# A change to a kernel

A Trainium2 kernel in Tile for eight cores. Each change is traced through the code before it is run; then its result is given, and at the end why.

## The inputs

From the reference program:

~~~python
D_MODEL = 2048
BATCH = 1
SEQ = 256
DEPTH = 1
GLA_HEADS = 4
GLA_KEY_DIM = D_MODEL // 2
GLA_VALUE_DIM = D_MODEL
GLA_HEAD_K = GLA_KEY_DIM // GLA_HEADS
GLA_HEAD_V = GLA_VALUE_DIM // GLA_HEADS
GK_RANK = 16
GATE_LOGIT_NORMALIZER = 16.0
CHUNK = 64
CONV_WIDTH = D_MODEL
CONV_K = 3
FFN_HIDDEN = ((8 * D_MODEL + 3 * 256 - 1) // (3 * 256)) * 256
EPS = 1e-6
IN_SPLITS = [
    GLA_KEY_DIM,
    GLA_KEY_DIM,
    GLA_VALUE_DIM,
    GLA_VALUE_DIM,
    GK_RANK,
    CONV_WIDTH,
    CONV_WIDTH,
    CONV_WIDTH,
    D_MODEL,
    D_MODEL,
]
IN_COLS = int(sum(IN_SPLITS))
SPLIT_IDX = [int(i) for i in np.cumsum(IN_SPLITS)[:-1]]
kernel_name = "hybrid_gla_shortconv_gated_merge"
_drawn_inputs = setup_float32
def setup_float32(seed: int = 0) -> dict:
    key = jax.random.key(0)
    ks = jax.random.split(key, 12)
    f32 = jnp.float32
    nrm = lambda k, shape, scale: jax.random.normal(k, shape, f32) * scale
    return {
        "x": nrm(ks[0], (BATCH, SEQ, D_MODEL), 1.0),
        "mix_norm_w": 1.0 + nrm(ks[1], (DEPTH, D_MODEL), 0.02),
        "w_in": nrm(ks[2], (DEPTH, D_MODEL, IN_COLS), D_MODEL ** -0.5),
        "w_gk_up": nrm(ks[3], (DEPTH, GK_RANK, GLA_KEY_DIM), GK_RANK ** -0.5),
        "b_gk_up": nrm(ks[4], (DEPTH, GLA_KEY_DIM), 0.1),
        "gla_norm_w": 1.0 + nrm(ks[5], (DEPTH, GLA_HEAD_V), 0.02),
        "conv_w": nrm(ks[6], (DEPTH, CONV_K, CONV_WIDTH), CONV_K ** -0.5),
        "w_out": nrm(ks[7], (DEPTH, D_MODEL, D_MODEL), D_MODEL ** -0.5),
        "ffn_norm_w": 1.0 + nrm(ks[8], (DEPTH, D_MODEL), 0.02),
        "w_gate_up": nrm(ks[9], (DEPTH, D_MODEL, 2 * FFN_HIDDEN), D_MODEL ** -0.5),
        "w_down": nrm(ks[10], (DEPTH, FFN_HIDDEN, D_MODEL), FFN_HIDDEN ** -0.5),
        "final_norm_w": 1.0 + nrm(ks[11], (D_MODEL,), 0.02),
    }
def setup_float32(seed=0):
    import zlib
    import numpy as np
    out = dict(_drawn_inputs(seed))
    spreads = {}
    factors = {'b_gk_up': 4.433, 'gla_norm_w': 8.0, 'ffn_norm_w': 4.424, 'final_norm_w': 2.909}
    for name, (base, spread) in spreads.items():
        noise = np.random.default_rng([zlib.crc32(name.encode()), seed]).standard_normal(out[name].shape)
        drawn = base * np.exp(spread * noise) if base else spread * noise
        out[name] = __import__('jax').numpy.asarray(drawn.astype(out[name].dtype))
    for name, factor in factors.items():
        out[name] = (out[name] * factor).astype(out[name].dtype)
    return out
def setup_inputs():
    return {k: jnp.asarray(v).astype(jnp.bfloat16) for k, v in setup_float32(0).items()}
~~~

## The kernel

This version passes the check below.

~~~python
import numpy as np
import concourse.bass as bass
from concourse import mybir
from concourse.libnrt import PhysicalAddress, get_dma_mask_from_physical, logical_to_physical_core_id
from concourse.masks import make_identity
BF = mybir.dt.bfloat16
F32 = mybir.dt.float32
AF = mybir.ActivationFunctionType
ALU = mybir.AluOpType
ET = mybir.EngineType
EPS = 1e-6
ALL8 = ("core_a", "core_b", "hbm")
def input_shard_spec():
    return {
        "b_gk_up": (None, ("core_a", "core_b")),
        "w_gk_up": (None, None, ("core_a", "core_b")),
        "conv_w": (None, None, ALL8),
        "ffn_norm_w": (None, ALL8),
        "gla_norm_w": (None, "hbm"),
        "final_norm_w": (ALL8,),
        "w_out": (None, None, ALL8),
        "w_down": (None, None, ALL8),
    }
def kernel(tc, ins, outs):
    nc = tc.nc
    out = outs[0]
    x, w_in, w_gu = ins["x"], ins["w_in"], ins["w_gate_up"]
    RG = [list(range(8))]
    mm, act, dve, pool_e, sp = nc.tensor.matmul, nc.scalar.activation, nc.vector, nc.gpsimd, nc.sync
    SYNC = mybir.DependencyInfo(mybir.DependencyClass.Sync, mybir.DependencyReason.DATA)
    sb_cm = tc.sbuf_pool(name="sb", bufs=1)
    ps_cm = tc.psum_pool(name="ps", bufs=1)
    with sb_cm as sb, ps_cm as ps:
        def T(shape, dt, name, tag=None):
            return sb.tile(shape, dt, name=name, tag=tag or name)
        def acc(shape, dt=F32, name="acc"):
            return ps.tile(shape, dt, name=name, tag="acc", bufs=5)
        def sm(shape, dt=F32, name="sm"):
            return ps.tile(shape, dt, name=name, tag="sm", bufs=3)
        scr = T([128, 2, 256], BF, "scr")
        ssr = T([128, 256], BF, "ssr")
        mr0 = T([128, 8, 2, 128], BF, "mr0")
        mr1 = [T([128, 8, 128], BF, f"mr1{b}") for b in range(2)]
        hr = T([128, 2, 2, 8, 128], BF, "hr")
        hsr = T([128, 256], BF, "hsr")
        ar = [T([128, 8, 256], BF, f"ar{c}") for c in range(6)]
        FW = (256, 192, 64)
        fr0 = T([128, 8, 136], F32, "fr0")
        fr1 = T([128, 8, 144], F32, "fr1")
        c1, c2 = 8 + FW[1] // 2, 8 + 128
        fr = [fr0[:, :, 0:129], fr1[:, :, 7:c1], fr1[:, :, c1:c2 + 1]]
        shared = [scr, ssr, mr0, *mr1, hr, hsr, *ar, fr0, fr1]
        NS = 16
        with tc.collective(replica_groups=RG, shared_outs=[s[0:64] if s is ar[5] else s[:] for s in shared], sems=NS) as cc, \
                tc.manual_schedule(engines={ET.PE, ET.Activation, ET.DVE, ET.SP, ET.Pool}):
            sems = list(cc.sems)
            def bcast(dst, src, pat):
                s = sems.pop(0)
                inc = cc.remote_dma_broadcast_einops(dst, src, remote_sem=s, repeat=pat)
                cc.wait_inc(s, inc, acquire=[dst])
            class Several:
                def __init__(self):
                    self.s, self.inc, self.dsts = sems.pop(0), 0, []
                def send(self, dst, src, pat):
                    self.inc += cc.remote_dma_broadcast_einops(dst, src, remote_sem=self.s, repeat=pat)
                    self.dsts.append(dst)
                def wait(self):
                    cc.wait_inc(self.s, self.inc, acquire=self.dsts)
            def sibling(dst, src):
                s = sems.pop(0)
                for arm in tc.SwitchCoreId([ET.Pool], n=256):
                    r = arm.logical % 8
                    to = logical_to_physical_core_id(arm.logical - r + (r ^ 1))
                    pa = PhysicalAddress.from_phys(to)
                    mask = get_dma_mask_from_physical(arm.pa.phys, to)
                    cc.remote_dma_fused([bass.RemoteDMATransfer(
                        dma_engine_mask=mask, srcs=[src], dsts=[bass.Dst(dst, rid=pa.rid, pnc=pa.pnc, write_sem=s.sem)])])
                cc.wait_inc(s, 16, acquire=[dst])
            warm = T([128, 256], BF, "warm")
            dve.memset(warm[:], 0.0)
            wps = acc([128, 256], F32, "wps")
            for i in range(12):
                mm(wps[:], lhsT=warm[:, 0:128], rhs=warm[:], start=True, stop=True)
            X = [T([128, 2048], BF, f"x{t}") for t in range(2)]
            xs = [[X[t][:, h * 1024:(h + 1) * 1024] for h in range(2)] for t in range(2)]
            crow = T([16, 128], BF, "crow")
            nc.scalar.dma_start(out=crow[:], in_=ins["mix_norm_w"][0, :].rearrange("(k p) -> k p", p=128))
            for h in range(2):
                for t in range(2):
                    (sp if h == 0 else nc.scalar).dma_start(out=xs[t][h], in_=x[0, t * 128:(t + 1) * 128, h * 1024:(h + 1) * 1024])
            nc.scalar.preload_act_table_set("natural_log_exp_and_others")
            pid = sp.partition_id()
            vpid = dve.partition_id()
            par = dve.snap(vpid % 2)
            opp = dve.snap(1 - vpid % 2)
            mycol = dve.snap(vpid * 256)
            qkcol = sp.snap((pid % 2) * 1024 + (pid // 2) * 256)
            chain = []
            def wload(dst, src, depth=3, paced=True):
                d = sp.dma_start(out=dst, in_=src)
                if paced:
                    if len(chain) >= depth:
                        tc.add_manual_dep(d.ins, chain[-depth], SYNC, reason="pace")
                    chain.append(d.ins.name)
                return d.ins
            held = {}
            def hold(key, ins_):
                held.setdefault(key, []).append(ins_)
            def release(key, after):
                for i_ in held.pop(key, []):
                    tc.add_manual_dep(i_, after.ins.name, SYNC, reason="hold")
            def kview(w, k0, k1, col):
                return w[0, k0 * 128:k1 * 128, col].rearrange("(k p) n -> p k n", p=128)
            def group(name, col0, n):
                tiles = []
                for i in range(2):
                    tl = T([128, 8, n], BF, f"{name}{i}")
                    wload(tl[:], kview(w_in, i * 8, (i + 1) * 8, bass.ds(pid * n + col0, n)))
                    tiles.append(tl)
                return lambda k, a=0, b=n: tiles[k // 8][:, k % 8, a:b]
            def group1(name, col0, n):
                tl = T([128, 16, n], BF, name)
                for i in range(2):
                    wload(tl[:, i * 8:i * 8 + 8, :], kview(w_in, i * 8, (i + 1) * 8, bass.ds(pid * n + col0, n)))
                return lambda k, a=0, b=n: tl[:, k, a:b]
            wqk = [T([128, 8, 256], BF, f"wqk{i}") for i in range(2)]
            for i in range(4):
                wload(wqk[i // 2][:, (i % 2) * 4:(i % 2) * 4 + 4, :], kview(w_in, i * 4, i * 4 + 4, bass.ds(qkcol, 256)), depth=6)
            def Wqk(k, a, b):
                return wqk[k // 8][:, k % 8, a:b]
            wv = [T([128, 8, 272], BF, f"wv{i}") for i in range(2)]
            for i in range(2):
                wload(wv[i][:, :, 256:272], kview(w_in, i * 8, i * 8 + 8, slice(6144, 6160)), paced=False)
                for j in range(2):
                    k0 = i * 8 + j * 4
                    wload(wv[i][:, j * 4:j * 4 + 4, 0:256], kview(w_in, k0, k0 + 4, bass.ds(pid * 256 + 2048, 256)), depth=6)
            pmf = T([128, 2], F32, "pmf")
            pm_np = np.zeros((8, 128, 2), np.float32)
            for r in range(8):
                for s in range(128):
                    if s % 16 < 2:
                        pm_np[r, s, 0] = float(r // 2 == s // 32)
                        pm_np[r, s, 1] = 1.0
            pm_d = nc.inline_tensor(pm_np)
            wload(pmf[:], pm_d[bass.ds(pid, 1), :, :].rearrange("a s n -> (a s) n"), paced=False)
            Wxc = group("wxc", 10256, 256)
            Wgc = group("wgc", 8208, 256)
            Wmb = group("wmb", 14352, 256)
            Wgb = group("wgb", 6160, 256)
            Wma = group1("wma", 12304, 256)
            Wg = group1("wg", 4096, 256)
            wo = [T([128, 8, 256], BF, f"wo{i}", tag=f"wv{i}") for i in range(2)]
            for i in range(2):
                wload(wo[i][:], kview(ins["w_out"], i * 8, i * 8 + 8, slice(0, 256)))
            gp0 = [T([128, 8, 384], BF, f"gp0{i}", tag=f"wxc{i}") for i in range(2)]
            up0 = [T([128, 8, 384], BF, f"up0{i}", tag=f"wgc{i}") for i in range(2)]
            for i in range(4):
                wload(gp0[i // 2][:, (i % 2) * 4:(i % 2) * 4 + 4, :],
                          kview(w_gu, i * 4, i * 4 + 4, bass.ds(pid * 704, 384)))
            for k0, k1, key in ((0, 2, None), (2, 4, "mg10"), (4, 6, "mg10"), (6, 8, "mg11"), (8, 12, "hr0"), (12, 16, "hr1")):
                d = wload(up0[k0 // 8][:, k0 % 8:k0 % 8 + k1 - k0, :],
                          kview(w_gu, k0, k1, bass.ds(pid * 704 + 5632, 384)), depth=4)
                if key:
                    hold(key, d)
            gu1 = [T([128, 8, 704], BF, f"gu1{i}", tag=["wma", "wg"][i]) for i in range(2)]
            for s_ in range(2):
                for i in range(2):
                    d = wload(gu1[i][:, :, s_ * 384:s_ * 384 + 320], kview(w_gu, i * 8, i * 8 + 8, bass.ds(pid * 704 + s_ * 5632 + 384, 320)))
                    if s_ == 0:
                        hold(["hr1", "hss"][i], d)
            wd = [T([128, 8 if c < 5 else 4, 256], BF, f"wd{c}", tag=["wqk0", "wqk1", "wmb0", "wmb1", "wgb0", "wgb1"][c]) for c in range(6)]
            wdv = ins["w_down"][0, :, :].rearrange("(r f) n -> f r n", r=8)
            for c in (0, 1, 5, 2, 3, 4):
                if c < 5:
                    wload(wd[c][:], wdv[c * 128:c * 128 + 128, :, :])
                else:
                    for b in range(2):
                        wload(wd[5][b * 64:b * 64 + 64, :, :], wdv[640:704, :, :].rearrange("f (a b) n -> b f a n", b=2)[b])
            fnw = ins["final_norm_w"]
            wfb = T([128, 256], BF, "wfb")
            wload(wfb[:], fnw[None, :].broadcast(0, 128) if hasattr(fnw[None, :], "broadcast") else fnw[None, :].to_broadcast([128, 256]))
            ident = T([128, 128], BF, "ident")
            make_identity(nc, ident[:])
            m01 = T([16, 1], F32, "m01")
            dve.tensor_scalar(m01[:], ident[0:16, 0:1], -1.0, None, op0=ALU.add)
            epsb = T([128, 1], F32, "epsb")
            pool_e.memset(epsb[:], EPS)
            crow2 = T([128, 128], BF, "crow2")
            wgk = T([128, 256], BF, "wgk")
            gkl = T([128, 2, 128], BF, "gkl")
            for z in (crow2, wgk, gkl):
                dve.memset(z[:], 0.0)
            ones = T([128, 128], BF, "ones")
            pool_e.memset(ones[:], 1.0)
            pool_e.dma_start(out=wgk[0:16, :], in_=ins["w_gk_up"][0, :, :])
            pool_e.dma_start(out=crow2[0:2, :], in_=ins["b_gk_up"][0, :].rearrange("(k p) -> k p", p=128))
            pool_e.dma_start(out=crow2[2:4, :], in_=ins["gla_norm_w"][0, :].rearrange("(k p) -> k p", p=128))
            pool_e.dma_start(out=crow2[4:10, :], in_=ins["conv_w"][0, :, :].rearrange("j (k p) -> (j k) p", p=128))
            pool_e.dma_start(out=crow2[10:12, :], in_=ins["ffn_norm_w"][0, :].rearrange("(k p) -> k p", p=128))
            zeros = T([128, 256], F32, "zeros")
            pool_e.memset(zeros[:], 0.0)
            cps = sm([128, 16], BF, "cps")
            nc.tensor.transpose(cps[:], crow[:, :], ident[0:16, 0:16])
            cw = T([128, 16], F32, "cw")
            dve.tensor_copy(cw[:], cps[:])
            pm = [T([128, 128], BF, f"pm{i}") for i in range(2)]
            xT = [T([128, 8, 256], BF, f"xT{h}") for h in range(2)]
            xTn = [T([128, 8, 256], BF, f"xTn{h}") for h in range(2)]
            ss = [[T([128, 1], F32, f"ss{t}{h}") for h in range(2)] for t in range(2)]
            junk = T([128, 1024], BF, "junk")
            junk2 = T([128, 1024], BF, "junk2")
            rs = [T([128, 1], F32, f"rs{t}") for t in range(2)]
            def rstd_of(dst, tmp, a, n):
                act(tmp, a, AF.Ln, scale=1.0 / n, bias=epsb[:])
                act(dst, tmp, AF.Exp, scale=-0.5)
            for h in range(2):
                tps = []
                for t in range(2):
                    tp = acc([128, 8, 128], BF, "tpx")
                    for k in range(8):
                        nc.tensor.transpose(tp[:, k, :], X[t][:, h * 1024 + k * 128:h * 1024 + (k + 1) * 128], ident[:])
                    tps.append(tp)
                for k in (0, 4):
                    for t in range(2):
                        if (t, h) != (0, 1) and (t, h, k) != (1, 0, 4):
                            dve.tensor_tensor(xT[h][:, k:k + 4, t * 128:(t + 1) * 128], tps[t][:, k:k + 4, :],
                                              cw[:, h * 8 + k:h * 8 + k + 4, None].to_broadcast([128, 4, 128]), op=ALU.mult)
                        else:
                            for j in range(k, k + 4):
                                act(xT[h][:, j, t * 128:(t + 1) * 128], tps[t][:, j, :], AF.Copy, scale=cw[:, h * 8 + j:h * 8 + j + 1])
            for h in range(2):
                act(junk[:], xs[0][h], AF.Square, accum_out=ss[0][h][:])
                dve.scalar_tensor_tensor(junk2[:], xs[1][h], 1.0, xs[1][h], op0=ALU.mult, op1=ALU.mult,
                                         accum_out=ss[1][h][:])
            dgh = [T([128, 128], BF, f"dgh{t}") for t in range(2)]
            dgl = [T([128, 128], BF, f"dgl{t}") for t in range(2)]
            rtmp = [T([128, 1], F32, f"rtmp{t}") for t in range(2)]
            for t in range(2):
                dve.tensor_tensor(rtmp[t][:], ss[t][0][:], ss[t][1][:], op=ALU.add)
            for t in range(2):
                act(rtmp[t][:], rtmp[t][:], AF.Ln, scale=1.0 / 2048, bias=epsb[:])
            for t in range(2):
                act(rs[t][:], rtmp[t][:], AF.Exp, scale=-0.5)
            for t in range(2):
                dve.tensor_scalar(dgh[t][:], ident[:], rs[t][:], None, op0=ALU.mult)
            for t in range(2):
                dve.scalar_tensor_tensor(dgl[t][:], ident[:], rs[t][:], dgh[t][:], op0=ALU.mult, op1=ALU.subtract)
            def xk(k, a=0, b=256):
                return xTn[k // 8][:, k % 8, a:b]
            def xr(k, a=0, b=256):
                return xT[k // 8][:, k % 8, a:b]
            def colmm(W, a, n=128, t0=0, t1=256, name="pc", xf=None, mid=None):
                p = acc([128, t1 - t0], F32, name)
                for k in range(16):
                    mm(p[:n, :], lhsT=W(k, a, a + n), rhs=(xf or xk)(k, t0, t1), start=(k == 0), stop=(k == 15))
                    if mid and k == 7:
                        mid()
                return p
            def halves(W, name, xf, mid={}):
                p = [acc([128, 256], F32, f"{name}{b}") for b in range(2)]
                n = 0
                for h, b in ((0, 0), (0, 1), (1, 0), (1, 1)):
                    for k in range(h * 8, h * 8 + 8):
                        mm(p[b][:], lhsT=W(k, b * 128, b * 128 + 128), rhs=xf(k), start=(k == 0), stop=(k == 15))
                        n += 1
                        if n in mid:
                            mid[n]()
                return p
            pqk = [acc([128, 256], F32, f"pqk{b}") for b in range(2)]
            for i in range(4):
                for b in range(2):
                    for k in range(i * 4, i * 4 + 4):
                        mm(pqk[b][:], lhsT=Wqk(k, b * 128, b * 128 + 128), rhs=xr(k), start=(k == 0), stop=(k == 15))
            def rms_rows():
                rbp = sm([128, 256], F32, "rbp")
                for t in range(2):
                    mm(rbp[:, t * 128:(t + 1) * 128], lhsT=ones[:], rhs=dgh[t][:], start=True, stop=False)
                    mm(rbp[:, t * 128:(t + 1) * 128], lhsT=ones[:], rhs=dgl[t][:], start=False, stop=True)
                rb = T([128, 256], F32, "rb")
                act(rb[:], rbp[:], AF.Copy)
                qk = T([128, 2, 256], BF, "qk")
                for b in range(2):
                    dve.tensor_tensor(qk[:, b, :], pqk[b][:], rb[:], op=ALU.mult)
                sibling(scr[:], qk[:])
                return rb, qk
            psv = [acc([128, 272], F32, f"psv{t}") for t in range(2)]
            for q_ in range(4):
                if q_ == 3:
                    rb, qk = rms_rows()
                for t in range(2):
                    for k in range(q_ * 4, q_ * 4 + 4):
                        mm(psv[t][:], lhsT=xr(k, t * 128, t * 128 + 128), rhs=wv[k // 8][:, k % 8, :], start=(k == 0), stop=(k == 15))
            pool_e.tensor_tensor(xTn[1][:], xT[1][:], rb[:, None, :].to_broadcast([128, 8, 256]), op=ALU.mult)
            vt = []
            for t in range(2):
                act(gkl[:, t, 0:16], psv[t][:, 256:272], AF.Copy, scale=rs[t][:])
            for t in range(2):
                v = T([128, 256], BF, f"v{t}")
                act(v[:], psv[t][:, 0:256], AF.Copy, scale=rs[t][:])
                vt.append(v)
            dve.tensor_tensor(xTn[0][:], xT[0][:], rb[:, None, :].to_broadcast([128, 8, 256]), op=ALU.mult)
            xo = T([128, 2, 256], BF, "xo")
            for t in range(2):
                dve.tensor_copy(xo[:, t, :], X[t][:, bass.ds(mycol, 256)])
            gkp = sm([128, 256], BF, "gkp")
            gklT = T([128, 256], BF, "gklT")
            cps2 = sm([128, 128], BF, "cps2")
            cw2 = T([128, 12], F32, "cw2")
            psgk = sm([128, 2, 256], F32, "psgk")
            def gk_t():
                for t in range(2):
                    nc.tensor.transpose(gkp[:, t * 128:(t + 1) * 128], gkl[:, t, :], ident[:])
                act(gklT[:], gkp[:], AF.Copy)
                nc.tensor.transpose(cps2[:], crow2[:, :], ident[:])
                act(cw2[:], cps2[:, 0:12], AF.Copy)
            def gk_mm():
                for d in range(2):
                    mm(psgk[:, d, :], lhsT=wgk[:, d * 128:(d + 1) * 128], rhs=gklT[:], start=True, stop=True)
            pxc = halves(Wxc, "pxc", xr, {8: gk_t, 16: gk_mm})
            xc = []
            za = [T([128, 256], F32, f"za{d}") for d in range(2)]
            zm = [T([128, 256], F32, f"zm{d}") for d in range(2)]
            B = [T([128, 256], F32, f"B{d}") for d in range(2)]
            E = T([128, 2, 2, 256], F32, "E")
            pM = T([128, 2], F32, "pM")
            gM = T([128, 2], F32, "gM")
            nb = T([128, 2, 2, 2], F32, "nb")
            for d in range(2):
                act(za[d][:], psgk[:, d, :], AF.Abs, bias=cw2[:, d:d + 1])
            for d in range(2):
                dve.tensor_scalar(zm[d][:], psgk[:, d, :], cw2[:, d:d + 1], 0.0, op0=ALU.add, op1=ALU.min)
            for d in range(2):
                act(za[d][:], za[d][:], AF.Exp, scale=-1.0)
                act(za[d][:], za[d][:], AF.Ln, bias=1.0)
            def mids(d):
                Bm = B[d][:].rearrange("p (c f) -> p c f", c=2)[:, :, 63]
                dve.tensor_scalar(nb[:, 0, d, :], Bm, -1.0 / 16, float(np.log(1.0 / 16)), op0=ALU.mult, op1=ALU.add)
                dve.tensor_scalar(nb[:, 1, d, :], Bm, 1.0 / 16, None, op0=ALU.mult)
                dve.tensor_tensor(pM[:, d:d + 1], B[d][:, 191:192], B[d][:, 63:64], op=ALU.subtract)
            for d in range(2):
                dve.tensor_tensor(zm[d][:], zm[d][:], za[d][:], op=ALU.subtract)
                if d == 1:
                    mids(0)
                dve.tensor_tensor_scan(B[d][:], zm[d][:], zeros[:], 0.0, op0=ALU.add, op1=ALU.add)
            mids(1)
            for d in range(2):
                for s_, sg_ in ((0, 1.0), (1, -1.0)):
                    for c in range(2):
                        act(E[:, s_, d, c * 128:c * 128 + 128], B[d][:, c * 128:c * 128 + 128], AF.Exp, scale=sg_ / 16,
                            bias=nb[:, s_, d, c:c + 1])
                act(gM[:, d:d + 1], pM[:, d:d + 1], AF.Exp, scale=1.0 / 16)
            for b in range(2):
                tt = T([128, 256], F32, f"xc{b}")
                dve.tensor_tensor(tt[:], pxc[b][:], rb[:], op=ALU.mult)
                xc.append(tt)
            u = []
            cv = []
            pgc = halves(Wgc, "pgc", xk)
            def conv(b):
                c1 = T([128, 256], F32, f"cv{b}")
                w0, w1, w2 = (cw2[:, 4 + 2 * j + b:5 + 2 * j + b] for j in range(3))
                dve.tensor_scalar(c1[:], u[b][:], w2, None, op0=ALU.mult)
                dve.scalar_tensor_tensor(c1[:, 1:], u[b][:, :255], w1, c1[:, 1:], op0=ALU.mult, op1=ALU.add)
                dve.scalar_tensor_tensor(c1[:, 2:], u[b][:, :254], w0, c1[:, 2:], op0=ALU.mult, op1=ALU.add)
                cv.append(c1)
            def u_mult():
                for b in range(2):
                    uu = T([128, 256], F32, f"u{b}")
                    dve.tensor_tensor(uu[:], pgc[b][:], xc[b][:], op=ALU.mult)
                    u.append(uu)
            qkd = T([128, 2, 2, 256], BF, "qkd")
            ke = T([128, 2, 128], BF, "ke")
            for i in range(2):
                pool_e.tensor_scalar(pm[i][:], ones[:], pmf[:, i:i + 1], None, op0=ALU.mult)
            for src, slot in ((qk, par), (scr, opp)):
                dve.tensor_tensor(qkd[:, bass.ds(slot, 1), :, :].rearrange("p a d f -> p (a d f)"),
                                  src[:].rearrange("p d f -> p (d f)"),
                                  E[:, bass.ds(slot, 1), :, :].rearrange("p a d f -> p (a d f)"), op=ALU.mult)
            qd, kd = qkd[:, 0], qkd[:, 1]
            for d in range(2):
                dve.tensor_scalar(ke[:, d, :], kd[:, d, 0:128], gM[:, d:d + 1], None, op0=ALU.mult)
            u_mult()
            tmb = []
            psc = sm([128, 384], F32, "psc")
            S = T([128, 384], BF, "S")
            S2 = T([128, 2, 128], BF, "S2")
            def scores():
                for j, (kt, ks, qs) in enumerate(((kd, 0, 0), (kd, 128, 128), (ke, 0, 128))):
                    for d in range(2):
                        mm(psc[:, j * 128:(j + 1) * 128], lhsT=kt[:, d, ks:ks + 128], rhs=qd[:, d, qs:qs + 128],
                           start=(d == 0), stop=(d == 1))
                dve.tensor_copy(S[:], psc[:])
                pool_e.affine_select(S2[:], S[:, 0:256].rearrange("p (a f) -> p a f", a=2), pattern=[[0, 2], [1, 128]],
                                     compare_op=ALU.is_ge, fill=0.0, base=0, channel_multiplier=-1)
                conv(0)
                conv(1)
            pmb = halves(Wmb, "pmb", xk, {16: scores})
            for b in range(2):
                tt = T([128, 256], F32, f"tmb{b}", tag=f"zm{b}")
                act(tt[:], pmb[b][:], AF.Copy)
                tmb.append(tt)
            pso = sm([128, 2, 256], F32, "pso")
            sqo = T([128, 2, 256], BF, "sqo", tag="qk")
            osb = T([128, 2, 256], F32, "osb", tag="junk")
            pss = sm([128, 256], F32, "pss")
            sss = T([16, 256], BF, "sss")
            def hi_lo(dst, p):
                hi = T([16, 256], BF, "hi")
                act(hi[:], p[0:16, :], AF.Copy)
                dve.scalar_tensor_tensor(dst[:], hi[:], m01[:], p[0:16, :], op0=ALU.mult, op1=ALU.add)
            def out_mm():
                for b in range(2):
                    bs = slice(b * 128, b * 128 + 128)
                    mm(pso[:, b, 0:128], lhsT=vt[0][:, bs], rhs=S2[:, 0, :], start=True, stop=True)
                    mm(pso[:, b, 128:256], lhsT=vt[0][:, bs], rhs=S[:, 256:384], start=True, stop=False)
                    mm(pso[:, b, 128:256], lhsT=vt[1][:, bs], rhs=S2[:, 1, :], start=False, stop=True)
                act(sqo[:], pso[:], AF.Square)
                act(osb[:], pso[:], AF.Copy)
            def sum_mm():
                for bb in range(2):
                    mm(pss[:], lhsT=ones[:], rhs=sqo[:, bb, :], start=(bb == 0), stop=(bb == 1))
                hi_lo(sss, pss)
                bcast(ssr[:], sss[:], "R p f -> S (R p) f")
            out_mm()
            pgb = halves(Wgb, "pgb", xk, {7: sum_mm})
            yb = []
            for b in range(2):
                y = T([128, 256], F32, f"yb{b}", tag=f"B{b}")
                dve.tensor_tensor(y[:], pgb[b][:], cv[b][:], op=ALU.mult)
                yb.append(y)
            ya = []
            def gla_norm():
                prs = sm([128, 256], F32, "prs")
                mm(prs[:], lhsT=pm[0][:], rhs=ssr[:], start=True, stop=True)
                ro = T([128, 256], F32, "ro", tag="rb")
                rstd_of(ro[:], ro[:], prs[:], 512)
                nc.scalar.preload_act_table_set("silu_and_others")
                for b in range(2):
                    y = T([128, 256], F32, f"ya{b}", tag=f"xc{b}")
                    dve.scalar_tensor_tensor(y[:], osb[:, b, :], cw2[:, 2 + b:3 + b], ro[:], op0=ALU.mult, op1=ALU.mult)
                    ya.append(y)
            pxo = sm([128, 2, 256], BF, "pxo")
            for t in range(2):
                for b in range(2):
                    nc.tensor.transpose(pxo[:, b, t * 128:(t + 1) * 128], xo[:, t, b * 128:(b + 1) * 128], ident[:])
            xoT = T([128, 2, 256], F32, "xoT", tag="junk2")
            dve.tensor_copy(xoT[:], pxo[:])
            xwT = [T([128, 256], F32, f"xwT{b}", tag=f"za{b}") for b in range(2)]
            wf5 = T([128, 2], F32, "wf5")
            dve.tensor_scalar(wf5[:], cw2[:, 10:12], 0.5, None, op0=ALU.mult)
            for b in range(2):
                dve.tensor_scalar(xwT[b][:], xoT[:, b, :], cw2[:, 10 + b:11 + b], None, op0=ALU.mult)
            mg0 = T([128, 2, 128], BF, "mg0")
            mg1 = [T([128, 128], BF, f"mg1{b}") for b in range(2)]
            def ma_act(b, t, p):
                ta = T([128, 128], F32, f"ta{b}{t}", tag=f"ta{b}")
                act(ta[:], p[:], AF.Tanh, scale=0.5)
                return ta
            def ma_ya(b, t, ta):
                dve.scalar_tensor_tensor(ta[:], ta[:], 1.0, ya[b][:, t * 128:t * 128 + 128], op0=ALU.add, op1=ALU.mult)
            def g_mm(b, t):
                p = colmm(Wg, b * 128, t0=t * 128, t1=t * 128 + 128, name="pg")
                sg = T([128, 128], F32, f"sg{b}{t}", tag=f"sg{b}")
                act(sg[:], p[:], AF.Silu)
                return sg
            def merge(b, t, ta, sg, dst):
                dve.tensor_tensor(ta[:], ta[:], sg[:], op=ALU.mult)
                return dve.tensor_tensor(dst, ta[:], yb[b][:, t * 128:t * 128 + 128], op=ALU.add)
            pma = [colmm(Wma, 0, t0=0, t1=128, name="pma", mid=gla_norm)]
            pma.append(colmm(Wma, 128, t0=0, t1=128, name="pma"))
            tas = [ma_act(b, 0, pma[b]) for b in range(2)]
            for b in range(2):
                act(tmb[b][:], tmb[b][:], AF.Tanh, scale=0.5)
            for b in range(2):
                ma_ya(b, 0, tas[b])
            for b in range(2):
                dve.scalar_tensor_tensor(yb[b][:], tmb[b][:], 1.0, yb[b][:], op0=ALU.add, op1=ALU.mult)
            for b in range(2):
                sg = g_mm(b, 0)
                merge(b, 0, tas[b], sg, mg0[:, b, :])
            bcast(mr0[:], mg0[:], "R p b f -> S p R b f")
            for b in range(2):
                ta = ma_act(b, 1, colmm(Wma, b * 128, t0=128, t1=256, name="pma"))
                ma_ya(b, 1, ta)
                sg = g_mm(b, 1)
                release(f"mg1{b}", merge(b, 1, ta, sg, mg1[b][:]))
                bcast(mr1[b][:], mg1[b][:], "R p f -> S p R f")
            nc.scalar.preload_act_table_set("natural_log_exp_and_others")
            hs = [T([128, 2, 128], BF, f"hs{t}") for t in range(2)]
            h1 = [T([128, 2, 128], F32, f"h1{t}", tag=["xT0", "xT1"][t]) for t in range(2)]
            ab = [T([128, 2, 128], BF, f"ab{t}") for t in range(2)]
            hsq = T([128, 2, 256], BF, "hsq")
            def wout_mm(p, t, db, bs, first, last):
                n = 0
                for b in bs:
                    for r in range(8):
                        rhs = mr0[:, r, b, :] if t == 0 else mr1[b][:, r, :]
                        mm(p[:], lhsT=wo[r // 4][:, (r * 2 + b) % 8, db * 128:db * 128 + 128], rhs=rhs,
                           start=(first and n == 0), stop=(last and n == 8 * len(bs) - 1))
                        n += 1
            hr1s = None
            def wout_evac(t, db, p):
                tsl = slice(t * 128, t * 128 + 128)
                d = dve.scalar_tensor_tensor(hs[t][:, db, :], p[:], wf5[:, db:db + 1], xwT[db][:, tsl], op0=ALU.mult, op1=ALU.add)
                a = act(ab[t][:, db, :], p[:], AF.Copy, scale=0.5)
                dve.scalar_tensor_tensor(h1[t][:, db, :], p[:], 0.5, xoT[:, db, tsl], op0=ALU.mult, op1=ALU.add)
                if t == 0:
                    bcast(hr[:, 0, db], hs[0][:, db, :], "R p f -> S p R f")
                else:
                    hr1s.send(hr[:, 1, db], hs[1][:, db, :], "R p f -> S p R f")
                if db == 1:
                    release(f"hr{t}", a if t == 0 else d)
            def wout_post(t):
                act(hsq[:, :, t * 128:t * 128 + 128], h1[t][:], AF.Square)
            ph = [acc([128, 128], F32, f"ph{b}") for b in range(2)]
            for db in range(2):
                wout_mm(ph[db], 0, db, (0, 1), True, True)
                wout_evac(0, db, ph[db])
            wout_post(0)
            hr1s = Several()
            ph1 = [acc([128, 128], F32, f"ph{b}") for b in range(2)]
            for db in range(2):
                wout_mm(ph1[db], 1, db, (0,), True, False)
            for db in range(2):
                wout_mm(ph1[db], 1, db, (1,), False, True)
                wout_evac(1, db, ph1[db])
            hr1s.wait()
            wout_post(1)
            hss = T([16, 256], BF, "hss")
            def hsum():
                p = sm([128, 256], F32, "phs")
                for b in range(2):
                    mm(p[:], lhsT=ones[:], rhs=hsq[:, b, :], start=(b == 0), stop=(b == 1))
                hi_lo(hss, p)
                bcast(hsr[:], hss[:], "R p f -> S (R p) f")
            h1n = [T([128, 256], F32, f"h1n{t}", tag=f"u{t}") for t in range(2)]
            rhx = T([128, 258], F32, "rhx")
            rt = [rhx[:, 256 + t:257 + t] for t in range(2)]
            def hnat(t):
                p = sm([128, 256], BF, "phn")
                for db in range(2):
                    nc.tensor.transpose(p[:, db * 128:(db + 1) * 128], ab[t][:, db, :], ident[:])
                return dve.tensor_tensor(h1n[t][:], p[:], xo[:, t, :], op=ALU.add)
            def hrstd():
                p = sm([128, 260], F32, "prh")
                mm(p[:, 0:256], lhsT=pm[1][:], rhs=hsr[:], start=True, stop=True)
                for t in range(2):
                    mm(p[:, 256 + t:257 + t], lhsT=hsr[:, t * 128:t * 128 + 128], rhs=pm[1][:, 0:1], start=True, stop=True)
                rstd_of(rhx[:], rhx[:], p[:, 0:258], 2048)
                nc.scalar.preload_act_table_set("silu_and_others")
            def gw(c, k):
                return gp0[k // 8][:, k % 8, c * 128:c * 128 + 128] if c < 3 else gu1[k // 8][:, k % 8, (c - 3) * 128:(c - 2) * 128]
            def uw(c, k):
                return up0[k // 8][:, k % 8, c * 128:c * 128 + 128] if c < 3 else gu1[k // 8][:, k % 8, 384 + (c - 3) * 128:384 + (c - 2) * 128]
            BK = [2 * r + b for b in range(2) for r in range(8)]
            def gu_mm(p, wf, sl, lo=0, hi=16, mid=None):
                for j in range(lo, hi):
                    k = BK[j]
                    if sl is None:
                        mm(p[:], lhsT=wf(k), rhs=hr[:, :, k % 2, k // 2, :], start=(j == 0), stop=(j == 15))
                    else:
                        mm(p[:, sl * 128:(sl + 1) * 128], lhsT=wf(k), rhs=hr[:, sl, k % 2, k // 2, :],
                           start=(j == 0), stop=(j == 15))
                    if mid and j == 7:
                        mid()
            aT = [T([128 if c < 5 else 64, 256], BF, f"aT{c}", tag=f"aT{c % 3}") for c in range(6)]
            ars = []
            def glu(c, pg, pu):
                n = 128 if c < 5 else 64
                gt = T([128, 256], F32, f"gt{c}", tag=["B0", "B1"][c % 2])
                dve.tensor_tensor(gt[:n, :], pg, rhx[:n, 0:256], op=ALU.mult)
                act(gt[:n, :], gt[:n, :], AF.Silu)
                dve.tensor_tensor(aT[c][:], gt[:n, :], pu, op=ALU.mult)
                if c in (0, 3, 4, 5):
                    ars.append(Several())
                ars[-1].send(ar[c][0:n], aT[c][:], "R p f -> S p R f")
                if c in (2, 3, 4, 5):
                    ars[-1].wait()
                if c == 5:
                    a5 = ar[5][:].rearrange("p (a b) f -> p b a f", b=2)
                    dve.tensor_copy(a5[64:128, 0], a5[0:64, 1])
            pgs = [acc([128, 256], F32, "pgg") for c in range(3)]
            for b in range(2):
                for c in range(3):
                    gu_mm(pgs[c], lambda k: gw(c, k), 0, b * 8, b * 8 + 8)
                    if (b, c) == (1, 0):
                        hsum()
                    if (b, c) == (1, 1):
                        release("hss", hnat(0))
                        hnat(1)
            for c in range(3):
                gu_mm(pgs[c], lambda k: gw(c, k), 1)
            for c in range(3):
                pu = acc([128, 256], F32, "puu")
                gu_mm(pu, lambda k: uw(c, k), None, mid=hrstd if c == 0 else None)
                glu(c, pgs[c][:], pu[:])
            for i in range(2):
                pool_e.tensor_copy(gu1[i][:, :, 320:384], gu1[i][:, :, 640:704])
            for c in range(3, 5):
                pg = acc([128, 256], F32, "pgg")
                pu = acc([128, 256], F32, "puu")
                gu_mm(pg, lambda k: gw(c, k), None)
                gu_mm(pu, lambda k: uw(c, k), None)
                glu(c, pg[:], pu[:])
            pm5 = acc([128, 256], F32, "pm5")
            gu_mm(pm5, lambda k: gu1[k // 8][:, k % 8, 256:384], None)
            glu(5, pm5[0:64, :], pm5[64:128, :])
            nc.scalar.preload_act_table_set("natural_log_exp_and_others")
            def down_mm(p, t, n0, n1, cs):
                for c in cs:
                    if c < 5:
                        for r in range(8):
                            mm(p[:], lhsT=ar[c][:, r, t * 128:(t + 1) * 128], rhs=wd[c][:, r, n0:n1],
                               start=(c == 0 and r == 0), stop=False)
                    else:
                        for a in range(4):
                            mm(p[:], lhsT=ar[5][:, 2 * a, t * 128:(t + 1) * 128], rhs=wd[5][:, a, n0:n1],
                               start=False, stop=(a == 3))
            def down_send(i, t, p, n0, n1):
                n = n1 - n0
                h2 = T([128, n], F32, f"h2{i}", tag=f"cv{i % 2}")
                fs = T([128, 8 + n // 2 + 1], F32, f"fs{i}")
                j3 = T([128, n], BF, f"j3{i}", tag=["S", "S2"][i % 2])
                dve.scalar_tensor_tensor(h2[:], p[:], rt[t], h1n[t][:, n0:n1], op0=ALU.mult, op1=ALU.add)
                sq, f0 = (7, 7) if i == 1 else (8 + n // 2, 8)
                act(j3[:], h2[:], AF.Square, accum_out=fs[:, sq:sq + 1])
                release(f"fr{i}", dve.tensor_tensor(fs[:, 8:8 + n // 2].bitcast(BF), h2[:], wfb[:, n0:n1], op=ALU.mult))
                bcast(fr[i], fs[:, f0:f0 + n // 2 + 1], "R p f -> S p R f")
            fsum = [T([128, 1], F32, f"fsum{t}") for t in range(3)]
            def rsum(i):
                src = fr0[:, :, 128] if i == 0 else fr1[:, :, 7] if i == 1 else fr1[:, :, c2]
                return dve.tensor_reduce(fsum[i][:], src, axis=mybir.AxisListType.X, op=ALU.add)
            def frv(t, r0, r1):
                return (fr1 if t else fr0)[:].bitcast(BF)[:, r0:r1, 16 * t:16 * t + 256]
            def rows(t, a, b):
                return out[0, t * 128:(t + 1) * 128, :].rearrange("p (r f) -> p r f", r=8)[:, :, a:b]
            n1 = FW[1]
            pd0 = acc([128, 256], F32, "pd0")
            pda = acc([128, n1], F32, "pda")
            pdb = acc([128, 256 - n1], F32, "pdb")
            down_mm(pd0, 0, 0, 256, range(5))
            down_mm(pda, 1, 0, n1, (0,))
            down_mm(pd0, 0, 0, 256, (5,))
            down_send(0, 0, pd0, 0, 256)
            down_mm(pda, 1, 0, n1, range(1, 6))
            ot0 = T([128, 8, 256], BF, "ot0", tag="wma")
            ot1 = T([128, 8, 256], BF, "ot1", tag="wg")
            def store(eng, t, ot, r0, r1):
                return eng.dma_start(out=out[0, t * 128:t * 128 + 128, r0 * 256:r1 * 256], in_=ot[:, r0:r1, :].rearrange("p r f -> p (r f)"))
            rsum(0)
            rf0 = T([128, 1], F32, "rf0")
            rstd_of(rf0[:], fsum[0][:], fsum[0][:], 2048)
            down_send(1, 1, pda, 0, n1)
            down_mm(pdb, 1, n1, 256, range(6))
            dve.tensor_scalar(ot0[:], frv(0, 0, 8), rf0[:], None, op0=ALU.mult)
            hold("fr2", store(sp, 0, ot0, 0, 8).ins)
            down_send(2, 1, pdb, n1, 256)
            rsum(1)
            bias1 = T([128, 1], F32, "bias1")
            dve.tensor_scalar(bias1[:], fsum[1][:], 1.0 / 2048, EPS, op0=ALU.mult, op1=ALU.add)
            rsum(2)
            rf1 = T([128, 1], F32, "rf1")
            act(rf1[:], fsum[2][:], AF.Ln, scale=1.0 / 2048, bias=bias1[:])
            act(rf1[:], rf1[:], AF.Exp, scale=-0.5)
            act(ot1[:, 6:8, :], frv(1, 6, 8), AF.Copy, scale=rf1[:])
            for r0, r1 in ((0, 2), (2, 6)):
                dve.tensor_scalar(ot1[:, r0:r1, :], frv(1, r0, r1), rf1[:], None, op0=ALU.mult)
                store(sp, 1, ot1, r0, r1)
            store(nc.scalar, 1, ot1, 6, 8)
~~~

## The check

Each version is built for the chip and then run in the instruction-level simulator with its race detector on. The run must end, and the outputs must be finite and agree with the reference within bounds. A version can fail by a data race, a semaphore race, a deadlock, NaN or inf, wrong values, a read of memory that it has not written, or a refusal by the build. The simulator fills memory that was never written with NaN and refuses most reads of bytes that still belong to an earlier tile. Tile gives a tile its slot at its first write; tiles of one tag take their slots in the order in which the code first writes them, while other ready work may be reordered; a deadlock over slots is found when the kernel is built. The race detector takes semaphore waits and drains, with what follows from them, as order. Queue order serves between TensorE's matmuls and transposes, except in the row-tile case below; on another engine it does not order a compute instruction's write after an earlier compute instruction's read, whatever the distance. It also counts as data races, when nothing orders them, two engines on one PSUM bank and 32-partition quadrant, reads included; two matmuls from different row tiles of one tiling mode into one bank and quadrant; and two Pool instructions in which different Q7 cores both read or both write the same 16 partitions, the cores being counted from each operand's start partition. A wait on an engine's compute instruction covers its earlier compute instructions. Most reads of SBUF or PSUM bytes last written under another tensor's name are refused, padding included.

## Change 1, to the kernel above

~~~diff
--- before.py
+++ after.py
@@ -38,6 +38,7 @@
         def sm(shape, dt=F32, name="sm"):
             return ps.tile(shape, dt, name=name, tag="sm", bufs=3)
         scr = T([128, 2, 256], BF, "scr")
+        gkr = T([128, 256], BF, "gkr")
         ssr = T([128, 256], BF, "ssr")
         mr0 = T([128, 8, 2, 128], BF, "mr0")
         mr1 = [T([128, 8, 128], BF, f"mr1{b}") for b in range(2)]
@@ -49,8 +50,8 @@
         fr1 = T([128, 8, 144], F32, "fr1")
         c1, c2 = 8 + FW[1] // 2, 8 + 128
         fr = [fr0[:, :, 0:129], fr1[:, :, 7:c1], fr1[:, :, c1:c2 + 1]]
-        shared = [scr, ssr, mr0, *mr1, hr, hsr, *ar, fr0, fr1]
-        NS = 16
+        shared = [scr, gkr, ssr, mr0, *mr1, hr, hsr, *ar, fr0, fr1]
+        NS = 17
         with tc.collective(replica_groups=RG, shared_outs=[s[0:64] if s is ar[5] else s[:] for s in shared], sems=NS) as cc, \
                 tc.manual_schedule(engines={ET.PE, ET.Activation, ET.DVE, ET.SP, ET.Pool}):
             sems = list(cc.sems)
@@ -94,6 +95,7 @@
             par = dve.snap(vpid % 2)
             opp = dve.snap(1 - vpid % 2)
             mycol = dve.snap(vpid * 256)
+            mykk = dve.snap(vpid * 2)
             qkcol = sp.snap((pid % 2) * 1024 + (pid // 2) * 256)
             chain = []
             def wload(dst, src, depth=3, paced=True):
@@ -128,12 +130,13 @@
                 wload(wqk[i // 2][:, (i % 2) * 4:(i % 2) * 4 + 4, :], kview(w_in, i * 4, i * 4 + 4, bass.ds(qkcol, 256)), depth=6)
             def Wqk(k, a, b):
                 return wqk[k // 8][:, k % 8, a:b]
-            wv = [T([128, 8, 272], BF, f"wv{i}") for i in range(2)]
-            for i in range(2):
-                wload(wv[i][:, :, 256:272], kview(w_in, i * 8, i * 8 + 8, slice(6144, 6160)), paced=False)
-                for j in range(2):
-                    k0 = i * 8 + j * 4
-                    wload(wv[i][:, j * 4:j * 4 + 4, 0:256], kview(w_in, k0, k0 + 4, bass.ds(pid * 256 + 2048, 256)), depth=6)
+            gwo = T([128, 2, 128], BF, "gwo")
+            dve.memset(gwo[:], 0.0)
+            wload(gwo[:, :, 0:16], w_in[0, bass.ds(pid * 256, 256), 6144:6160].rearrange("(k p) n -> p k n", p=128), paced=False)
+            wv = [T([128, 8, 256], BF, f"wv{i}") for i in range(2)]
+            for i in range(4):
+                wload(wv[i // 2][:, (i % 2) * 4:(i % 2) * 4 + 4, :],
+                      kview(w_in, i * 4, i * 4 + 4, bass.ds(pid * 256 + 2048, 256)), depth=6)
             pmf = T([128, 2], F32, "pmf")
             pm_np = np.zeros((8, 128, 2), np.float32)
             for r in range(8):
@@ -187,12 +190,10 @@
             pool_e.memset(epsb[:], EPS)
             crow2 = T([128, 128], BF, "crow2")
             wgk = T([128, 256], BF, "wgk")
-            gkl = T([128, 2, 128], BF, "gkl")
-            for z in (crow2, wgk, gkl):
-                dve.memset(z[:], 0.0)
+            dve.memset(crow2[:], 0.0)
             ones = T([128, 128], BF, "ones")
             pool_e.memset(ones[:], 1.0)
-            pool_e.dma_start(out=wgk[0:16, :], in_=ins["w_gk_up"][0, :, :])
+            pool_e.dma_start(out=wgk[:].rearrange("(r k) n -> r k n", r=8), in_=ins["w_gk_up"][:, :, :].to_broadcast([8, 16, 256]))
             pool_e.dma_start(out=crow2[0:2, :], in_=ins["b_gk_up"][0, :].rearrange("(k p) -> k p", p=128))
             pool_e.dma_start(out=crow2[2:4, :], in_=ins["gla_norm_w"][0, :].rearrange("(k p) -> k p", p=128))
             pool_e.dma_start(out=crow2[4:10, :], in_=ins["conv_w"][0, :, :].rearrange("j (k p) -> (j k) p", p=128))
@@ -204,7 +205,8 @@
             cw = T([128, 16], F32, "cw")
             dve.tensor_copy(cw[:], cps[:])
             pm = [T([128, 128], BF, f"pm{i}") for i in range(2)]
-            xT = [T([128, 8, 256], BF, f"xT{h}") for h in range(2)]
+            xTa = T([128, 16, 256], BF, "xT")
+            xT = [xTa[:, h * 8:h * 8 + 8, :] for h in range(2)]
             xTn = [T([128, 8, 256], BF, f"xTn{h}") for h in range(2)]
             ss = [[T([128, 1], F32, f"ss{t}{h}") for h in range(2)] for t in range(2)]
             junk = T([128, 1024], BF, "junk")
@@ -228,6 +230,8 @@
                         else:
                             for j in range(k, k + 4):
                                 act(xT[h][:, j, t * 128:(t + 1) * 128], tps[t][:, j, :], AF.Copy, scale=cw[:, h * 8 + j:h * 8 + j + 1])
+            xown = T([128, 2, 256], BF, "xown")
+            dve.tensor_copy(xown[:], xTa[:, bass.ds(mykk, 2), :])
             for h in range(2):
                 act(junk[:], xs[0][h], AF.Square, accum_out=ss[0][h][:])
                 dve.scalar_tensor_tensor(junk2[:], xs[1][h], 1.0, xs[1][h], op0=ALU.mult, op1=ALU.mult,
@@ -271,6 +275,12 @@
                 for b in range(2):
                     for k in range(i * 4, i * 4 + 4):
                         mm(pqk[b][:], lhsT=Wqk(k, b * 128, b * 128 + 128), rhs=xr(k), start=(k == 0), stop=(k == 15))
+            pgk = sm([128, 256], F32, "pgk")
+            for k in range(2):
+                mm(pgk[:], lhsT=gwo[:, k, :], rhs=xown[:, k, :], start=(k == 0), stop=(k == 1))
+            gkp = T([16, 256], BF, "gkp")
+            act(gkp[:], pgk[0:16, :], AF.Copy)
+            bcast(gkr[:], gkp[:], "R p f -> S (R p) f")
             def rms_rows():
                 rbp = sm([128, 256], F32, "rbp")
                 for t in range(2):
@@ -283,40 +293,35 @@
                     dve.tensor_tensor(qk[:, b, :], pqk[b][:], rb[:], op=ALU.mult)
                 sibling(scr[:], qk[:])
                 return rb, qk
-            psv = [acc([128, 272], F32, f"psv{t}") for t in range(2)]
+            psv = [acc([128, 256], F32, f"psv{t}") for t in range(2)]
             for q_ in range(4):
                 if q_ == 3:
                     rb, qk = rms_rows()
                 for t in range(2):
                     for k in range(q_ * 4, q_ * 4 + 4):
                         mm(psv[t][:], lhsT=xr(k, t * 128, t * 128 + 128), rhs=wv[k // 8][:, k % 8, :], start=(k == 0), stop=(k == 15))
-            pool_e.tensor_tensor(xTn[1][:], xT[1][:], rb[:, None, :].to_broadcast([128, 8, 256]), op=ALU.mult)
+            gkn = T([128, 256], BF, "gkn")
+            dve.tensor_tensor(gkn[:], gkr[:], rb[:], op=ALU.mult)
+            pool_e.tensor_tensor(xTn[1][:], xT[1], rb[:, None, :].to_broadcast([128, 8, 256]), op=ALU.mult)
             vt = []
             for t in range(2):
-                act(gkl[:, t, 0:16], psv[t][:, 256:272], AF.Copy, scale=rs[t][:])
-            for t in range(2):
                 v = T([128, 256], BF, f"v{t}")
-                act(v[:], psv[t][:, 0:256], AF.Copy, scale=rs[t][:])
+                act(v[:], psv[t][:], AF.Copy, scale=rs[t][:])
                 vt.append(v)
-            dve.tensor_tensor(xTn[0][:], xT[0][:], rb[:, None, :].to_broadcast([128, 8, 256]), op=ALU.mult)
+            dve.tensor_tensor(xTn[0][:], xT[0], rb[:, None, :].to_broadcast([128, 8, 256]), op=ALU.mult)
             xo = T([128, 2, 256], BF, "xo")
             for t in range(2):
                 dve.tensor_copy(xo[:, t, :], X[t][:, bass.ds(mycol, 256)])
-            gkp = sm([128, 256], BF, "gkp")
-            gklT = T([128, 256], BF, "gklT")
             cps2 = sm([128, 128], BF, "cps2")
             cw2 = T([128, 12], F32, "cw2")
             psgk = sm([128, 2, 256], F32, "psgk")
             def gk_t():
-                for t in range(2):
-                    nc.tensor.transpose(gkp[:, t * 128:(t + 1) * 128], gkl[:, t, :], ident[:])
-                act(gklT[:], gkp[:], AF.Copy)
                 nc.tensor.transpose(cps2[:], crow2[:, :], ident[:])
                 act(cw2[:], cps2[:, 0:12], AF.Copy)
             def gk_mm():
                 for d in range(2):
-                    mm(psgk[:, d, :], lhsT=wgk[:, d * 128:(d + 1) * 128], rhs=gklT[:], start=True, stop=True)
-            pxc = halves(Wxc, "pxc", xr, {8: gk_t, 16: gk_mm})
+                    mm(psgk[:, d, :], lhsT=wgk[:, d * 128:(d + 1) * 128], rhs=gkn[:], start=True, stop=True)
+            pxc = halves(Wxc, "pxc", xr, {4: gk_t, 8: gk_mm})
             xc = []
             za = [T([128, 256], F32, f"za{d}") for d in range(2)]
             zm = [T([128, 256], F32, f"zm{d}") for d in range(2)]
@@ -487,7 +492,8 @@
                 bcast(mr1[b][:], mg1[b][:], "R p f -> S p R f")
             nc.scalar.preload_act_table_set("natural_log_exp_and_others")
             hs = [T([128, 2, 128], BF, f"hs{t}") for t in range(2)]
-            h1 = [T([128, 2, 128], F32, f"h1{t}", tag=["xT0", "xT1"][t]) for t in range(2)]
+            h1a = T([128, 2, 2, 128], F32, "h1", tag="xT")
+            h1 = [h1a[:, t] for t in range(2)]
             ab = [T([128, 2, 128], BF, f"ab{t}") for t in range(2)]
             hsq = T([128, 2, 256], BF, "hsq")
             def wout_mm(p, t, db, bs, first, last):
@@ -511,7 +517,7 @@
                 if db == 1:
                     release(f"hr{t}", a if t == 0 else d)
             def wout_post(t):
-                act(hsq[:, :, t * 128:t * 128 + 128], h1[t][:], AF.Square)
+                act(hsq[:, :, t * 128:t * 128 + 128], h1[t], AF.Square)
             ph = [acc([128, 128], F32, f"ph{b}") for b in range(2)]
             for db in range(2):
                 wout_mm(ph[db], 0, db, (0, 1), True, True)
~~~

### Trace

1. The diff, in its order.
- New shared tile `gkr` [128,256] BF, added to `shared`; `NS` 16 to 17.
- `mykk = vpid*2`, a DVE register value.
- `gwo` [128,2,128]: DVE memset, then an SP load of 16 columns. `wv` narrows from 272 to 256 columns.
- `gkl` and its memset go, and so does the memset of `wgk`. `wgk` is filled on 128 partitions by one broadcast DMA.
- `xT0`/`xT1` become halves of one tile `xTa`, tag `xT`.
- `xown` [128,2,256]: a DVE copy at a register offset.
- `pgk` (PSUM tag `sm`), `gkp` [16,256] in SBUF, a broadcast to `gkr`.
- `psv` narrows to 256. `gkn` is new; the PSUM `gkp`, `gklT` and two transposes go. The mids move to 4 and 8.
- `h1` becomes `h1a`, tag `xT`.

2. Algebra of the split contraction. Core pid loads rows `pid*256 .. +256` of columns 6144:6160, folded as `(k p) n -> p k n`, so k=0 holds rows 256·pid+p and k=1 holds 128 more. `xown` takes `xTa[:, 2·pid : 2·pid+2]`. Core 0 takes chunks 0,1; core 3 takes 6,7; core 7 takes 14,15, which ends exactly at 16. The chunks agree, and `xTa` already carries the mix norm weight. The partial lacks the row's rstd, which `gkn = gkr * rb` supplies along the token axis. Then `wgk` with row 16r+k equal to w_gk_up[k] sums over r and k at once: the full low-rank product.

3. Does the gather land as 16r+p? `"R p f -> S (R p) f"` with a [16,256] source fills 8·16 = 128 partitions of `gkr`, the same form as `bcast(ssr[:], sss[:], ...)`. Every partition of `gkr` is written before `gkn` reads it, and `cc.wait_inc(s, inc, acquire=[dst])` stands between.

4. Semaphores. Pops afterwards: gkr 1, sibling 1, ssr 1, mr0 1, mr1 2, hr t=0 2, `hr1s` 1, hsr 1, `ars` for c=0,3,4,5: 4, fr 3. Sum 17, equal to `NS`. Each has one target on its own semaphore, so no increment meets another wait.

5. Could the cores wait on each other in a ring? The `gkr` send depends on `pgk`, which needs only local `gwo` and `xown`. The sibling send comes later on every core, in the same order. `gk_mm` at n=8 holds PE for `gkn`, but every core's `gkp` has been issued before that point. No cycle.

6. `gwo` bytes: the memset covers all 128 columns, then the DMA writes 0:16 under the same tile name, so the dependency is tracked. `pgk` has M=128, with rows 16..127 zero; only `pgk[0:16, :]` is read. Accumulation is start at k=0, stop at k=1, in one bank of its own.

7. PSUM `sm`, three slots, order of first writes: cps, pgk, rbp, cps2, psgk. cps2 takes the slot of cps, read long before by `dve.tensor_copy(cw...)`. psgk takes that of pgk, read by the ACT copy into `gkp`. psc next takes that of rbp, read into `rb`. None of these readers stands behind the writer it frees. The `acc` order is unchanged, and [128,256] F32 is 1 KiB of a bank.

8. `xown` against its writers: `xTa` is written by DVE multiplies and ACT copies, and the register slice reads it after both. The dependency is on the tile, so the ACT writes are awaited. The register comes from `dve.snap`, and the reader is DVE.

9. The tag `xT`: `xTa` is 16·256·2 = 8192 bytes and `h1a` 2048. Last reads of `xTa` are the `pxc` matmuls and the two `xTn` multiplies; `h1a` is first written in `wout_evac`. `h1[t][:, db, :]` has shape [128,128], and the Square reads [128,2,128] into a like-shaped slice. `xT[1]` without `[:]` is already an access pattern and is used as one.

10. Space. Added: gkr 512, gwo 512, xown 1024, gkp 512, gkn 512 = 3072. Removed: gkl 512, gklT 512, wv 2·256 = 512. Growth is 1536 bytes per partition; the tiles sum to roughly 198 KiB of about 208, so it fits.

11. The `wgk` DMA. Destination `wgk[:].rearrange("(r k) n -> r k n", r=8)`: dims are r stepping 16 rows ×8, k stepping 1 row ×16, n ×256. Source [1,16,256] broadcast to [8,16,256]: steps 0, 256, 1; shapes agree. Question: does the second dimension address partitions? The Trainium skill's DMA page warns that an SBUF-side pattern whose non-leading dim steps whole partitions mis-addresses on the chip. Taken literally, partition 16r would receive 16·512 = 8192 bytes along its row, and the other partitions of `wgk`, no longer memset, would stay unwritten. Against that, 16 steps of one row end exactly where the next r begins, so r and k fold into one 128-row leading dim in order. The page's example `(k p) f -> p k f` does not fold. Whether the printed pattern is folded, or indexed flat, before descriptors are made is not in the printed lines. This stays open as the one real risk.

12. Would values drift? Eight bf16 partials, then one more rounding after `rb`, replace a single bf16 rounding of the sum. The errors are of order 2^-9 relative per term, and the gate is divided by 16. Small against the bounds.

13. Remaining engines: the memset, the copies and `gkn` are SBUF on DVE, starting at partition 0. The PSUM read of `pgk` is by ACT. Pool touches no PSUM.

14. Weighing. Semaphore count, slot order, space and algebra all close. The riskiest new access is the split-partition write of `wgk`; the line that would close it is the in-order `"(r k) n -> r k n"`, which covers each of the 128 rows once and folds. If it is not folded, the first failure would be a read of unwritten `wgk` in `gk_mm`. The forecast leans to a pass, with that reservation.

Verdict before the run: it passes the check (chance of passing: 66 in 100).

### Result

The version read memory that it had not written, or went out of bounds.

~~~text
concourse.bass_interp.WorkerFailure: Worker process crashed during simulation: 1 (exit code 1), 2 (exit code 1), 4 (exit code 1), 5 (exit code 1), 6 (exit code 1), 7 (exit code 1), 8 (exit code 1)
Worker 1 raised ValueError: wgk_238: access pattern [[4096, 8], [1, 4096]] at element offset 0, with 2-byte elements, spans bytes [0, 8192) of each partition, counted from the tensor's first byte there, but the tensor's bytes there are [0, 512). On trn2 a run past the end does not wrap into the next partition: it lands on whatever is allocated after the tensor in the same one. Keep the access inside the tensor, or allocate one tensor that covers the whole range
(The other workers' errors are in this exception's `raised`, and on stderr.)
~~~

## Trying a fix

Step 11 left this open. In `wgk_238` the pattern [[4096, 8], [1, 4096]] folds k into n, not into r: 4096 elements of 2 bytes span [0, 8192) against [0, 512). Each `wgk` destination must step partitions only in dim 0, so eight 16-row DMAs fit.

~~~diff
--- before.py
+++ after.py
@@ -194,5 +194,6 @@
             ones = T([128, 128], BF, "ones")
             pool_e.memset(ones[:], 1.0)
-            pool_e.dma_start(out=wgk[:].rearrange("(r k) n -> r k n", r=8), in_=ins["w_gk_up"][:, :, :].to_broadcast([8, 16, 256]))
+            for r in range(8):
+                pool_e.dma_start(out=wgk[r * 16:r * 16 + 16, :], in_=ins["w_gk_up"][0, :, :])
             pool_e.dma_start(out=crow2[0:2, :], in_=ins["b_gk_up"][0, :].rearrange("(k p) -> k p", p=128))
             pool_e.dma_start(out=crow2[2:4, :], in_=ins["gla_norm_w"][0, :].rearrange("(k p) -> k p", p=128))
~~~

Each DMA writes 16 rows of 512 bytes inside `wgk`, and 8 times 16 covers all 128 partitions, so `gk_mm` reads only written bytes. No tile, slot or semaphore of `cc` is added. The remaining risk is a fault hidden until now in the `gkr` broadcast, the register slice for `xown`, or the shared slot `xT`; their counts and shapes close on the printed lines. Chance of passing: 82 in 100.

The patched version passed the check.

The run confirms that `wgk` loads inside its own bytes and that `gk_mm` and the rest of change 1 pass the check; the patched version was not run on a chip. The patch cures the fault. It keeps all of the split contraction and gives up only the single broadcast DMA: eight loads now stand on the Pool queue in its place, ahead of the `crow2` loads.

## Why change 1 failed

The rule is on the Trainium skill's DMA page: the partition of an SBUF-side pattern comes from dim 0 only, and later steps are applied inside that partition's row (measured on trn2). The refusal puts it in the terms of the page's companion rule, that a run past the tensor's end does not wrap into the next partition.

Before the change the load of `wgk[0:16, :]` had its 16 partitions in dim 0, and the memset covered the other rows.

On a chip the failing line would be harmful: by the same page the data lands in unrelated SBUF bytes. Further, 120 partitions of `wgk`, no longer memset, would keep stale contents (not run).

The trace in hindsight. Step 11 found the line, stated the rule and computed the run's length, then argued against it while leaving it open: "r and k fold into one 128-row leading dim in order". That was assumed. The rule as printed names any non-leading dim that steps whole partitions and has no exemption for patterns that could fold. The skill's example `(k p) f -> p k f` was read as the limit of the rule, though it is only an instance of it. The source should have warned too: its zero-step leading dim of 8 cannot fold with its k, while its k and n are contiguous and merge. Step 14 then listed this as a reservation instead of the finding. Its guess at the first failure, "a read of unwritten `wgk` in `gk_mm`", was also wrong: the run stopped at the DMA's own access, which leaves the tensor.

Step 10 is loose: its growth of 1536 bytes is right, but no sum is shown for "roughly 198 KiB". The patched version passed, so the counts of steps 4, 7 and 10 hid no second fault that the check finds.

To carry over. When a DMA's SBUF side is rearranged so that a dim after the first steps whole partitions, compare the bytes of the later dims with the tile's row: anything past the row leaves the tensor, even if the split dims are in order and could be folded. The page exempts only a destination walked through a DGE shape register, which may step partitions in later dims.
